# Attention phase: prompt scores for two heads at a time on half-height PE tiles, with a compact query buffer and four score slots

A Trainium2 kernel in raw Bass, reviewed for correctness before it was run.

## The reference

~~~python
import jax, jax.numpy as jnp
from jax import lax
import numpy as np
D_MODEL = 1024
BATCH = 1
SEQ = 1024
DEPTH = 1
DEC_BATCH = 8
DEC_SEQ = 16
PAST_LEN = 512
CHUNK = 64
LEFT_CHUNKS = 8
BAND_CHUNKS = LEFT_CHUNKS + 1
HEAD_DIM = 64
N_HEADS_A = 8
N_HEADS_B = 8
D_A = N_HEADS_A * HEAD_DIM
D_B = N_HEADS_B * HEAD_DIM
D_MIX = D_A + D_B
N_IDX_HEADS = 8
IDX_DIM = 32
TOPK_MAX = 256
MAX_REL = 128
N_REL = 2 * MAX_REL + 1
D_FF = 2816
ROPE_THETA = 10000.0
EPS = 1e-6
Q_BLOCK = 128
PROJ_SIZES = (D_A, D_A, D_A, D_B, D_B, D_B, N_IDX_HEADS * IDX_DIM, IDX_DIM, N_IDX_HEADS)
D_IN = sum(PROJ_SIZES)
kernel_name = "hybrid_chunk_band_dsa_streaming_step"
def _rmsnorm(x, g):
    xf = x.astype(jnp.float32)
    y = xf * lax.rsqrt(jnp.mean(xf * xf, axis=-1, keepdims=True) + EPS)
    return (y * g.astype(jnp.float32)).astype(x.dtype)
def _swiglu(h, wg, wu, wd):
    return (jax.nn.silu(h @ wg) * (h @ wu)) @ wd
def _macaron_ffn(x, g, wg, wu, wd):
    return x + 0.5 * _swiglu(_rmsnorm(x, g), wg, wu, wd)
def _rope(x, pos):
    half = x.shape[-1] // 2
    inv = ROPE_THETA ** (-jnp.arange(half, dtype=jnp.float32) / half)
    ang = pos.astype(jnp.float32)[:, None] * inv[None, :]
    cos, sin = jnp.cos(ang), jnp.sin(ang)
    if x.ndim == 4:
        cos, sin = cos[:, None, :], sin[:, None, :]
    xf = x.astype(jnp.float32)
    x1, x2 = xf[..., :half], xf[..., half:]
    return jnp.concatenate([x1 * cos - x2 * sin, x2 * cos + x1 * sin], axis=-1).astype(x.dtype)
def _mixer_inputs(x, pos, g, w_in):
    b, n, _ = x.shape
    p = _rmsnorm(x, g) @ w_in
    cuts = [int(c) for c in np.cumsum(PROJ_SIZES)[:-1]]
    qa, ka, va, qb, kb, vb, qi, ki, wi = jnp.split(p, cuts, axis=-1)
    hA = lambda t: t.reshape(b, n, N_HEADS_A, HEAD_DIM)
    hB = lambda t: t.reshape(b, n, N_HEADS_B, HEAD_DIM)
    qi = qi.reshape(b, n, N_IDX_HEADS, IDX_DIM)
    return (hA(qa), hA(ka), hA(va), _rope(hB(qb), pos), _rope(hB(kb), pos), hB(vb),
            _rope(qi, pos), _rope(ki, pos), wi)
def _rel_bias(rel_bias, dist):
    return rel_bias[:, jnp.clip(dist, -MAX_REL, MAX_REL) + MAX_REL].astype(jnp.float32)
def _band_attn_prompt(q, k, v, rel_bias):
    b, s, h, d = q.shape
    nc = s // CHUNK
    chunked = lambda t: t.reshape(b, nc, CHUNK, h, d)
    pad = ((0, 0), (LEFT_CHUNKS, 0), (0, 0), (0, 0), (0, 0))
    kc = jnp.pad(chunked(k), pad)
    vc = jnp.pad(chunked(v), pad)
    k_band = jnp.concatenate([kc[:, j:j + nc] for j in range(BAND_CHUNKS)], axis=2)
    v_band = jnp.concatenate([vc[:, j:j + nc] for j in range(BAND_CHUNKS)], axis=2)
    qi = jnp.arange(CHUNK)
    kj = jnp.arange(BAND_CHUNKS * CHUNK)
    dist = LEFT_CHUNKS * CHUNK + qi[:, None] - kj[None, :]
    bias = _rel_bias(rel_bias, dist)
    valid = (jnp.arange(nc)[:, None] + kj[None, :] // CHUNK) >= LEFT_CHUNKS
    sc = jnp.einsum('bcqhd,bckhd->bchqk', chunked(q), k_band).astype(jnp.float32) * (d ** -0.5)
    sc = jnp.where(valid[None, :, None, None, :], sc + bias[None, None], -jnp.inf)
    p = jax.nn.softmax(sc, axis=-1).astype(v.dtype)
    o = jnp.einsum('bchqk,bckhd->bcqhd', p, v_band)
    return o.reshape(b, s, h * d)
def _band_attn_sample(q, k_new, v_new, k_cache, v_cache, rel_bias):
    b, n, h, d = q.shape
    L = k_cache.shape[1]
    k = jnp.concatenate([k_cache, k_new], axis=1)
    v = jnp.concatenate([v_cache, v_new], axis=1)
    dist = (L + jnp.arange(n))[:, None] - jnp.arange(L + n)[None, :]
    sc = jnp.einsum('bqhd,bkhd->bhqk', q, k).astype(jnp.float32) * (d ** -0.5)
    sc = sc + _rel_bias(rel_bias, dist)[None]
    p = jax.nn.softmax(sc, axis=-1).astype(v.dtype)
    o = jnp.einsum('bhqk,bkhd->bqhd', p, v)
    return o.reshape(b, n, h * d)
def _dsa_attend(q, qi, wi, k, v, ki, adm, k_sel):
    isc = jax.nn.relu(jnp.einsum('bqhd,bsd->bqhs', qi, ki).astype(jnp.float32) * (IDX_DIM ** -0.5))
    isc = jnp.einsum('bqhs,bqh->bqs', isc, wi.astype(jnp.float32) * (N_IDX_HEADS ** -0.5))
    isc = jnp.where(adm, isc, -jnp.inf)
    _, idx = lax.top_k(isc, k_sel)
    valid = jnp.take_along_axis(jnp.broadcast_to(adm, isc.shape), idx, axis=-1)
    kg = jax.vmap(lambda kk, ii: kk[ii])(k, idx)
    vg = jax.vmap(lambda vv, ii: vv[ii])(v, idx)
    sc = jnp.einsum('bqhd,bqkhd->bqhk', q, kg).astype(jnp.float32) * (q.shape[-1] ** -0.5)
    sc = jnp.where(valid[:, :, None, :], sc, -jnp.inf)
    p = jax.nn.softmax(sc, axis=-1).astype(v.dtype)
    return jnp.einsum('bqhk,bqkhd->bqhd', p, vg)
def _dsa_prompt(q, k, v, qi, ki, wi, k_sel):
    b, s, h, d = q.shape
    nb = s // Q_BLOCK
    to_blocks = lambda t: jnp.moveaxis(t.reshape((b, nb, Q_BLOCK) + t.shape[2:]), 1, 0)
    key_chunk = jnp.arange(s) // CHUNK
    def block(args):
        qb, qib, wib, bi = args
        qpos = bi * Q_BLOCK + jnp.arange(Q_BLOCK)
        adm = key_chunk[None, :] <= (qpos // CHUNK)[:, None]
        return _dsa_attend(qb, qib, wib, k, v, ki, adm[None], k_sel)
    o = lax.map(block, (to_blocks(q), to_blocks(qi), to_blocks(wi), jnp.arange(nb)))
    return jnp.moveaxis(o, 0, 1).reshape(b, s, h * d)
def _dsa_sample(q, k_new, v_new, qi, ki_new, wi, k_cache, v_cache, ki_cache, k_sel):
    n = q.shape[1]
    k = jnp.concatenate([k_cache, k_new], axis=1)
    v = jnp.concatenate([v_cache, v_new], axis=1)
    ki = jnp.concatenate([ki_cache, ki_new], axis=1)
    adm = jnp.ones((1, n, k.shape[1]), dtype=bool)
    o = _dsa_attend(q, qi, wi, k, v, ki, adm, k_sel)
    return o.reshape(q.shape[0], n, -1)
def setup_inputs(seed: int = 0) -> dict:
    key = jax.random.key(seed)
    ks = jax.random.split(key, 20)
    f32 = jnp.float32
    nrm = lambda k, shape, scale: jax.random.normal(k, shape, f32) * scale
    a_len = min(LEFT_CHUNKS * CHUNK, PAST_LEN)
    return {
        "x_prompt": nrm(ks[0], (BATCH, SEQ, D_MODEL), 1.0),
        "x_sample": nrm(ks[1], (DEC_BATCH, DEC_SEQ, D_MODEL), 1.0),
        "cache_a_k": nrm(ks[2], (DEPTH, DEC_BATCH, a_len, N_HEADS_A, HEAD_DIM), 1.0),
        "cache_a_v": nrm(ks[3], (DEPTH, DEC_BATCH, a_len, N_HEADS_A, HEAD_DIM), 1.0),
        "cache_b_k": nrm(ks[4], (DEPTH, DEC_BATCH, PAST_LEN, N_HEADS_B, HEAD_DIM), 1.0),
        "cache_b_v": nrm(ks[5], (DEPTH, DEC_BATCH, PAST_LEN, N_HEADS_B, HEAD_DIM), 1.0),
        "cache_idx_k": nrm(ks[6], (DEPTH, DEC_BATCH, PAST_LEN, IDX_DIM), 1.0),
        "ffn1_norm": 1.0 + nrm(ks[7], (DEPTH, D_MODEL), 0.01),
        "ffn1_w_gate": nrm(ks[8], (DEPTH, D_MODEL, D_FF), D_MODEL ** -0.5),
        "ffn1_w_up": nrm(ks[9], (DEPTH, D_MODEL, D_FF), D_MODEL ** -0.5),
        "ffn1_w_down": nrm(ks[10], (DEPTH, D_FF, D_MODEL), D_FF ** -0.5),
        "mix_norm": 1.0 + nrm(ks[11], (DEPTH, D_MODEL), 0.01),
        "w_in": nrm(ks[12], (DEPTH, D_MODEL, D_IN), D_MODEL ** -0.5),
        "rel_bias": nrm(ks[13], (DEPTH, N_HEADS_A, N_REL), 0.1),
        "w_out": nrm(ks[14], (DEPTH, D_MIX, D_MODEL), D_MIX ** -0.5),
        "ffn2_norm": 1.0 + nrm(ks[15], (DEPTH, D_MODEL), 0.01),
        "ffn2_w_gate": nrm(ks[16], (DEPTH, D_MODEL, D_FF), D_MODEL ** -0.5),
        "ffn2_w_up": nrm(ks[17], (DEPTH, D_MODEL, D_FF), D_MODEL ** -0.5),
        "ffn2_w_down": nrm(ks[18], (DEPTH, D_FF, D_MODEL), D_FF ** -0.5),
        "final_norm": 1.0 + nrm(ks[19], (D_MODEL,), 0.01),
    }
def reference(x_prompt, x_sample, cache_a_k, cache_a_v, cache_b_k, cache_b_v, cache_idx_k,
              ffn1_norm, ffn1_w_gate, ffn1_w_up, ffn1_w_down, mix_norm, w_in, rel_bias, w_out,
              ffn2_norm, ffn2_w_gate, ffn2_w_up, ffn2_w_down, final_norm):
    s = x_prompt.shape[1]
    n = x_sample.shape[1]
    past = cache_b_k.shape[2]
    pos_p = jnp.arange(s)
    pos_s = past + jnp.arange(n)
    k_sel_p = min(TOPK_MAX, s // 4)
    k_sel_s = min(TOPK_MAX, (past + n) // 4)
    a_keep = min(LEFT_CHUNKS * CHUNK, s)
    yp, ys = x_prompt, x_sample
    akp, avp, bkp, bvp, ikp = [], [], [], [], []
    aks, avs, bks, bvs, iks = [], [], [], [], []
    for l in range(DEPTH):
        yp = _macaron_ffn(yp, ffn1_norm[l], ffn1_w_gate[l], ffn1_w_up[l], ffn1_w_down[l])
        qa, ka, va, qb, kb, vb, qi, ki, wi = _mixer_inputs(yp, pos_p, mix_norm[l], w_in[l])
        o_a = _band_attn_prompt(qa, ka, va, rel_bias[l])
        o_b = _dsa_prompt(qb, kb, vb, qi, ki, wi, k_sel_p)
        yp = yp + jnp.concatenate([o_a, o_b], axis=-1) @ w_out[l]
        yp = _macaron_ffn(yp, ffn2_norm[l], ffn2_w_gate[l], ffn2_w_up[l], ffn2_w_down[l])
        akp.append(ka[:, s - a_keep:])
        avp.append(va[:, s - a_keep:])
        bkp.append(kb)
        bvp.append(vb)
        ikp.append(ki)
        ys = _macaron_ffn(ys, ffn1_norm[l], ffn1_w_gate[l], ffn1_w_up[l], ffn1_w_down[l])
        qa, ka, va, qb, kb, vb, qi, ki, wi = _mixer_inputs(ys, pos_s, mix_norm[l], w_in[l])
        o_a = _band_attn_sample(qa, ka, va, cache_a_k[l], cache_a_v[l], rel_bias[l])
        o_b = _dsa_sample(qb, kb, vb, qi, ki, wi, cache_b_k[l], cache_b_v[l], cache_idx_k[l], k_sel_s)
        ys = ys + jnp.concatenate([o_a, o_b], axis=-1) @ w_out[l]
        ys = _macaron_ffn(ys, ffn2_norm[l], ffn2_w_gate[l], ffn2_w_up[l], ffn2_w_down[l])
        aks.append(ka)
        avs.append(va)
        bks.append(kb)
        bvs.append(vb)
        iks.append(ki)
    yp = _rmsnorm(yp, final_norm)
    ys = _rmsnorm(ys, final_norm)
    return (yp, ys,
            jnp.stack(akp), jnp.stack(avp), jnp.stack(bkp), jnp.stack(bvp), jnp.stack(ikp),
            jnp.stack(aks), jnp.stack(avs), jnp.stack(bks), jnp.stack(bvs), jnp.stack(iks))
_drawn_inputs = setup_inputs
def setup_inputs(seed=0):
    import zlib
    import numpy as np
    out = dict(_drawn_inputs(seed))
    spreads = {}
    factors = {'ffn1_norm': 6.085,
     'mix_norm': 4.82,
     'rel_bias': 8.0,
     'ffn2_norm': 37.512,
     'final_norm': 32.196,
     'cache_a_k': 7.082,
     'cache_a_v': 8.0,
     'cache_b_v': 2.819}
    for name, (base, spread) in spreads.items():
        noise = np.random.default_rng([zlib.crc32(name.encode()), seed]).standard_normal(out[name].shape)
        drawn = base * np.exp(spread * noise) if base else spread * noise
        out[name] = __import__('jax').numpy.asarray(drawn.astype(out[name].dtype))
    for name, factor in factors.items():
        out[name] = (out[name] * factor).astype(out[name].dtype)
    return out
~~~

## The kernel before

This version passed the check below.

Parts that the change does not touch are left out, as marked.

~~~python
from contextlib import ExitStack
import numpy as np
import concourse.bass as bass
from concourse import mybir
F32 = mybir.dt.float32
F32R = mybir.dt.float32r
BF16 = mybir.dt.bfloat16
ALU = mybir.AluOpType
ACT = mybir.ActivationFunctionType
AX = mybir.AxisListType
P = 128
D = 1024
KT = D // P
SEQ, DEC_B, DEC_S, PAST = 1024, 8, 16, 512
NP = SEQ // P
NT = NP + 1
ROWS = NT * P
FF = 2816
FB = 256
FSTEPS = FF // FB
CH = 3
NCH = NT // CH
CW = CH * P
H, HD = 8, 64
HT = H * HD // P
CHUNK, LEFT = 64, 8
IH, ID = 8, 32
TOPK = 256
SEL_S = min(TOPK, (PAST + DEC_S) // 4)
MAXREL = 128
BAND = LEFT * CHUNK + P
KS = PAST + DEC_S
N_QKV = 3 * H * HD
N_IDX = IH * ID + ID + IH
EPS = 1e-6
NEG = -1.0e30
GONE = -3.0e38
UNSEEN = -2.0e38
FIRST = 3.0e38
SBUF_START, SBUF_END = 16512, 229344
# ... lines 41 to 51 left out
class TileNorm:
    SLOTS = NT + 5
    SS, V, SD, R, A, B = range(6)
    def __init__(self, nc, ctx, tag, st, ident, g_dram, g_bc, junk, rows, out, turned=True):
        self.st, self.ident, self.g_dram, self.g_bc, self.junk = st, ident, g_dram, g_bc, junk
        self.rows, self.out = rows, out
        sem = lambda n: ctx.enter_context(nc.semaphore(f"{tag}_{n}"))
# ... lines 59 to 97 left out
    def hi(self, act, t, dst, xp):
        act.wait_ge(self.s_tr, t + 1)
        act.activation(dst, xp.rearrange("p (k c) -> p k c", k=KT), ACT.Copy).then_inc(self.s_hi, 1)
    def lo(self, dve, t, dst, hi, xp):
        dve.wait_ge(self.s_hi, t + 1)
# ... lines 103 to 109 left out
HALF = P // 2
BLOCK = ((0, 0), (1, 0), (1, 1))
C11, C22, C21 = range(3)
NOP = 7
B11, B21, B22, T1, T2, T3, T4 = range(NOP)
STEPS = FF // FB
PHASES = 2 * STEPS
CHUNK_T = ((0, 4), (4, NT))
SEQ_STEADY = [(0, 1), (0, 2), (0, 7), (1, 1), (1, 2), (0, 6), (1, 7), (1, 6), (0, 5), (1, 5), (0, 4), (0, 3), (1, 4), (1, 3)]
SEQ_ONE = (1, 2, 6, 7, 5, 3, 4)
UK = 2
UNITS = FF // P // UK
GT = 3
GROUPS = NT // GT
# ... lines 124 to 128 left out
class RowSums:
    def __init__(self, nc, ctx, tag, at):
# ... lines 131 to 133 left out
        sem = lambda n: ctx.enter_context(nc.semaphore(f"{tag}_{n}"))
# ... lines 135 to 148 left out
    def act_blocks_hi(self, act, t, xh):
        act.activation(self.x[:, t, 0, 0:2, :, :].rearrange("p o k c -> p (o k) c"), xh[:, :, 0:HALF], ACT.Copy).then_inc(self.s_hi, 1)
        act.activation(self.x[:, t, 0, B22, :, :], xh[:, 4:8, HALF:P], ACT.Copy).then_inc(self.s_hi, 1)
    def act_sums_hi(self, act, t):
        act.wait_ge(self.s_sum, 4 * t + 4)
        act.activation(self.x[:, t, 0, T1:NOP, :, :], self.f[t][:, T1:NOP, :, :], ACT.Copy).then_inc(self.s_shi, 1)
    def blocks_lo(self, eng, t, xh):
        hi = lambda a, b: self.x[:, t, 0, a:b, :, :].bitcast(F32)
# ... lines 157 to 164 left out
class GateUpWeights:
    BYTES = 8192 + 8192 + 4096 + 8192
    def __init__(self, nc, ctx, tag, at, w):
# ... lines 168 to 173 left out
        sem = lambda n: ctx.enter_context(nc.semaphore(f"{tag}_{n}"))
# ... lines 175 to 202 left out
    def act_lower_hi(self, act, n):
        act.wait_ge(self.s_raw, 16 * (n + 1))
        act.activation(self.bhi[:], self.raw[:, 4:8, :], ACT.Copy).then_inc(self.s_hi, 1)
    def act_first_hi(self, act, n):
        act.wait_ge(self.s_sum, 4 * n + 2)
        act.activation(self.part[:, 0:4, P:FB], self.raw[:, 0:4, 0:P], ACT.Copy).then_inc(self.s_hi, 1)
    def act_sums_hi(self, act, n):
        act.wait_ge(self.s_sum, 4 * n + 4)
        act.activation(self.shi[:], self.sum[:], ACT.Copy).then_inc(self.s_hi, 1)
    def dve_sums_lo(self, dve, n):
        dve.wait_ge(self.s_hi, 3 * n + 3)
        dve.tensor_tensor(self.slo[:, 0:2], self.sum[:, 0:2], self.shi[:, 0:2].bitcast(F32), ALU.subtract)
        dve.tensor_tensor(self.slo[:, 2:4], self.sum[:, 2:4], self.shi[:, 2:4].bitcast(F32), ALU.subtract).then_inc(self.s_slo, 1)
def ffn_phase(nc, tag, st, ident, x_rows, first, xhT, wg, wu, wd, g_next, hid, T, early, mid_of, store):
# ... lines 217 to 219 left out
    def lasting(name):
        mine.append(nc.alloc_semaphore(name))
        return mine[-1]
    with ExitStack() as ctx:
        sem = lambda n: lasting(f"{tag}_{n}") if first else ctx.enter_context(nc.semaphore(f"{tag}_{n}"))
        sb = lambda n, shape, dt, at: nc.alloc_sbuf_tensor_at(f"{tag}_{n}", shape, dt, offset=at)
        OPS = SBUF_START + 736
        GH0 = OPS + NT * 2 * NOP * 4 * HALF * 4
        UP = GH0 + 2 * ROWS * 4
        GH1 = UP + GateUpWeights.BYTES
        GATE = GH1 + 2 * ROWS * 4
        TMP = GATE + GateUpWeights.BYTES
# ... lines 232 to 236 left out
        A, B = OPS, SBUF_START + 736 + 10272 + NT * D * 4 + 3 * KT * N_IDX * 4
# ... lines 238 to 263 left out
        pX, pY, pV, pT = (ctx.enter_context(nc.psum_tensor(f"{tag}_p{n}", [P, 2, 512], F32)) for n in ("X", "Y", "V", "T"))
# ... lines 265 to 275 left out
        OPENING = [(0, 0), (1, 0), (0, 1), (1, 1)] if first else [(0, 0), (0, 1)]
        STEADY = 2 if first else 1
# ... lines 278 to 294 left out
        N = [(t1 - t0) * HALF for t0, t1 in CHUNK_T]
# ... lines 296 to 298 left out
        NQ = GROUPS * UNITS
# ... lines 300 to 313 left out
        def _(sp):
# ... lines 315 to 333 left out
            def load_unit(q):
                k0, gi = UK * (q % UNITS), q // UNITS
                if q >= 3:
                    sp.wait_ge(s_dlo, q - 1)
                sp.dma_start(raw_d[slot(q)][:], wd_v[:, k0:k0 + UK, :]).then_inc(s_unit_in[slot(q)], 16)
                stored(sp, q % UNITS - 1)
                stored(sp, q % UNITS)
                sp.dma_start(raw_h[slot(q)][:], hid_v[:, k0:k0 + UK, gi * GT * P:(gi + 1) * GT * P]).then_inc(s_unit_in[slot(q)], 16)
            def load_rows(gi):
                for t in range(gi * GT, (gi + 1) * GT):
# ... lines 344 to 377 left out
        def _(pool):
# ... lines 379 to 412 left out
            else:
                for i in range(4):
                    pool.wait_ge(s_put[i], 16 * len(range(i, NT, 4)))
        def act_copy(act, p, i, c):
            f, half = BLOCK[i]
            dst = half_rows(gh[p // 2 % 2], f, half, c) if p % 2 == 0 else by_tile(tu[c][:, i, :])
            act.wait_ge(s_prod, done[p, c, (1, 6, 5)[i]])
            act.activation(dst, by_tile(pX[:, c, 0:N[c]]), ACT.Copy).then_inc(s_copy, 1)
        def act_silu_11(act, p, c):
            a = half_rows(gh[p // 2 % 2], 0, 0, c)
# ... lines 423 to 460 left out
        def act_split(act, q):
            act.wait_ge(s_unit_in[slot(q)], 32 * ((q + 1) // 2 if q else 1))
            if q >= 3:
                unit_done(act, q - 2)
            act.activation(d_hi[slot(q)][:], raw_d[slot(q)][:], ACT.Copy).then_inc(s_dhi, 1)
            act.activation(h_hi[slot(q)][:], raw_h[slot(q)][:], ACT.Copy).then_inc(s_dhi, 1)
        def act_split_rows(act, t):
            if not store:
# ... lines 469 to 503 left out
        TURN_AT, SPLIT_AT = (3, 5, 7), (4, 6, 8)
        SLOTS_1 = 9
        LAST = NT - GT
# ... lines 507 to 670 left out
        def _(dve):
            def scale(t):
                if t >= 2:
                    dve.wait_ge(n0.s_tr, t - 1)
# ... lines 675 to 871 left out
EARLY = 16
KEYS_AT, PAIRS_AT = 5, (8, 48, 91)
WC = 256
NCHUNK = 2 * N_QKV // WC
IDX_AT = 2 * N_QKV
IC = 4 * ID
SELB_AT = [P * t * (t + 1) // 2 for t in range(NP + 1)]
class EarlyWeights:
    def __init__(self, nc, ctx, at, w_in):
# ... lines 881 to 884 left out
        self.s_raw, self.s_hi, self.s_lo = (ctx.enter_context(nc.semaphore(f"w_{n}")) for n in ("loaded", "hi", "split"))
    def sp(self, sp):
        sp.dma_start(self.raw[:], self.w_in.rearrange("a (k p) n -> p (a k) n", p=P)[:, :, IDX_AT:IDX_AT + N_IDX]).then_inc(self.s_raw, 16)
    def act(self, act):
        act.wait_ge(self.s_raw, 16)
        act.activation(self.hi[:], self.raw[:], ACT.Copy).then_inc(self.s_hi, 1)
    def dve(self, dve):
        dve.wait_ge(self.s_hi, 1)
# ... lines 893 to 898 left out
def wi_phase(nc, at_x, at, xT, ident, selb, late_acc, pre, stale, w_in, rel_bias, urel, cos, sin, cache_idx, proj, idx_p, idx_s):
# ... lines 900 to 904 left out
    with ExitStack() as ctx:
        sem = lambda n: ctx.enter_context(nc.semaphore(f"{tag}_{n}"))
# ... lines 907 to 937 left out
        pw = [ctx.enter_context(nc.psum_tensor(f"{tag}_pw{i}", [P, 512], F32)) for i in range(3)]
        ps = [ctx.enter_context(nc.psum_tensor(f"{tag}_ps{i}", [P, D], F32)) for i in range(2)]
# ... lines 940 to 955 left out
        TILES = list(range(TOPK // P, NP))
        PAIRS = [TILES[i:i + 2] for i in range(0, len(TILES), 2)]
# ... lines 958 to 1000 left out
        def act_hi(act, c, slot, w):
            act.wait_ge(s_raw, 16 * c + 16)
            if not (isinstance(c, int) and c < 2):
                act.wait_ge(s_grp, NT * c - NT)
            act.activation(w_hi[slot][:, :, 0:w], raw[:, :, 0:w], ACT.Copy).then_inc(s_whi, 1)
        def act_unit(act, key, dst, src_cols, func, scale):
            u = unit_of[key]
            act.wait_ge(s_pf, u + 1)
            act.activation(dst, ps[u % 2][:, 0:src_cols] if len(dst.shape) == 2 else
                           ps[u % 2][:, 0:src_cols].rearrange("p (h c) -> p h c", c=P), func, scale=scale).then_inc(s_pd, 1)
        def act_index(act, key):
            if key == "keys":
# ... lines 1013 to 1034 left out
        def act_evac(act, c, slot, k):
            if not (isinstance(k, int) and k == 0):
                act.wait_ge(s_put[slot], 16 * k)
            for t in range(NT):
                act.wait_ge(s_grp, NT * c + t + 1)
                act.activation(stage[slot][:, t, :], pw[t % 3][:, 0:WC], ACT.Copy).then_inc(s_ev, 1)
                for key in after_group.get(NT * c - NT + t, ()) if isinstance(c, int) else ():
                    act_index(act, key)
# ... lines 1043 to 1049 left out
        def _(act):
            for t in range(NT):
                act.wait_ge(s_grp, t + 1)
                act.activation(idx[:, t, :], pw[t % 3][:, 0:N_IDX], ACT.Copy).then_inc(s_ev, 1)
                if t == 2:
                    act_hi(act, 1, 1, WC)
# ... lines 1056 to 1150 left out
        def _(dve):
# ... lines 1152 to 1156 left out
            x = idx[:, :, 0:9 * ID].rearrange("p t (h f) -> p t h f", f=ID)
            rotate(dve, x, rx_i, cs_t[:, :, 0:HD // 2:2], sn_t[:, :, 0:HD // 2:2], s_ich, 0).then_inc(s_ich, 1)
            dve.wait_ge(s_ich, 3)
            dve.sem_inc(s_idx, 1)
# ... lines 1161 to 1275 left out
FAR = BAND - 2 * MAXREL
NEAR = BAND - FAR
SHARE = 2.6
def attn_plan():
    heads = [(x, t, h) for x in range(2) for t in range(NP) for h in range(H)]
    tiles = [(x, t) for x in range(2) for t in range(NP)]
    plan = [("prep", 0, 0), ("score", 0), ("score", 1)]
    for g, (x, t, h) in enumerate(heads):
        n = tiles.index((x, t))
        if h == 4 and n + 1 < len(tiles):
            plan.append(("prep",) + tiles[n + 1])
        plan.append(("turn", g))
        if g + 2 < len(heads):
            plan.append(("score", g + 2))
        if g >= 1:
            plan.append(("value", g - 1))
        if h == 2 and n >= 1:
            plan.append(("out",) + tiles[n - 1])
    plan += [("value", len(heads) - 1), ("out",) + tiles[-1]]
    return heads, plan
def sample_plan(n):
    plan = [("keys", 0), ("keys", 1), ("score", 0)]
    for s in range(n):
# ... lines 1299 to 1311 left out
def attn_phase(nc, at, ident, selb, acc, proj, urel, caches, oT_hi, oT_lo, outs):
    tag = "t"
    proj_v = proj.rearrange("(t p) n -> p t n", p=P)
    FW = H * HD
    with ExitStack() as ctx:
        sem = lambda n: ctx.enter_context(nc.semaphore(f"{tag}_{n}"))
        keep = Plan(nc, tag, at)
        keep.at += 4 * SEQ
        acc6 = Plan(nc, tag, SBUF_END - 4 * ROWS)("acc6", [P, SEQ - P], F32)
        sc = keep("sc", [P, 3, D], F32)
        m8 = keep("m8", [P, 8], F32)
        at_bias = keep.at
        bias = keep("bias", [P, H, BAND], F32)
        pT = keep("pT", [P, 2, D], F32)
        osb = keep("osb", [P, 2, FW], F32)
        small = keep("small", [P, 2, 8], F32)
        sums = keep("sums", [P, 2, H], F32)
        rec = keep("rec", [P, 2, H], F32)
        flip_s = keep("flip_s", [P, H, DEC_S], F32)
        at_big = keep.at
        rows = keep("rows", [P, 2, FW], F32)
        qT = keep("qT", [P, 2, H, P], F32)
        kT, v = [None, None], [None, None]
        kT[0], v[0] = keep("kT0", [P, HT, SEQ], F32), keep("v0", [P, NP, FW], F32)
        rel = Plan(nc, tag, keep.at)
        kT[1], v[1] = keep("kT1", [P, HT, SEQ], F32), keep("v1", [P, NP, FW], F32)
        raw = rel("raw", [P, H, NEAR], F32)
        flip = rel("flip", [P, P], F32)
        assert rel.at <= keep.at
        assert keep.at <= SBUF_END - 2 * KT * ROWS * 4
        smp = Plan(nc, tag, at_big)
# ... lines 1343 to 1355 left out
        ps = [ctx.enter_context(nc.psum_tensor(f"{tag}_ps{i}", [P, D], F32)) for i in range(2)]
        pt = [ctx.enter_context(nc.psum_tensor(f"{tag}_pt{i}", [P, 512], F32)) for i in range(2)]
        po = ctx.enter_context(nc.psum_tensor(f"{tag}_po", [P, 512], F32))
        pm = ctx.enter_context(nc.psum_tensor(f"{tag}_pm", [P, 512], F32))
# ... lines 1360 to 1376 left out
        NH = len(heads)
        NTT = 2 * NP
# ... lines 1379 to 1413 left out
                order += [(("k",) + e[1:], 0), (("q",) + e[1:], 0)]
            elif e[0] == "out":
                order += [(("o",) + e[1:], 1)]
        order += [((("sk", "sq")[j], x), 0) for x in range(2) for j in range(2)]
        order += [(("so", s), 1) for s in range(len(items))]
        for key, by in order:
            use(key, by)
        keys_in_order = [k for k, _ in order]
        def sc_of(g, a, b):
            return sc[:, g % 3, a:b]
        def in_halves(a):
            return a.rearrange("p (h c) -> p h c", h=2)
        def both_halves(g):
            return in_halves(ps[g % 2][:])[:, :, 0:KS // 2]
        def pe_misc(pe, key):
            m = misc[key]
            if m:
                prev = keys_in_order[m - 1]
                pe.wait_ge(s_ma, m)
                if lo_n[prev]:
                    pe.wait_ge(s_ml, lo_n[prev])
# ... lines 1435 to 1437 left out
        def _(sp):
# ... lines 1439 to 1457 left out
            for dst, c, r0, r1 in outs:
                sp.dma_start(dst, proj[r0:r1, c:c + FW]).then_inc(s_out, 16)
            sp.wait_ge(s_t, units[NH - 1][-1][0] + 1)
            sp.wait_ge(s_o, NH)
            for h in range(H):
                sp.dma_start(raw_s[h * DEC_S:(h + 1) * DEC_S, :],
# ... lines 1464 to 1467 left out
            def cached_keys(s):
                x, b = items[s]
                if s >= 2:
                    sp.wait_ge(s_t, kunits[s - 2][-1] + 1)
                sp.dma_start(kc[s % 2][:], caches[x][0][0, b].rearrange("(k p) h d -> p k (h d)", p=P)).then_inc(s_kc[s % 2], 16)
            def cached_values(s):
                x, b = items[s]
                if s >= 2:
                    sp.wait_ge(s_o, NH + s - 1)
                sp.dma_start(vc[s % 2][:], caches[x][1][0, b].rearrange("(k p) h d -> p k (h d)", p=P)).then_inc(s_vc[s % 2], 16)
                r = SEQ + b * DEC_S
                sp.dma_start(vn[s % 2][:], proj[r:r + DEC_S, x * N_QKV + 2 * FW:x * N_QKV + 3 * FW]).then_inc(s_vc[s % 2], 16)
            cached_keys(0)
            for s in range(len(items)):
                if s + 1 < len(items):
                    cached_keys(s + 1)
                cached_values(s)
            sp.wait_ge(s_out, 16 * len(outs))
        @block.gpsimd
        def _(pool):
            pool.memset(flip[:], 0.0).then_inc(s_flip, 1)
            pool.memset(flip_s[:], 0.0).then_inc(s_flip, 1)
            pool.wait_ge(s_flip, 2)
            pool.affine_select(out=flip[:], in_=flip[:], compare_op=ALU.not_equal, fill=1.0, base=1 - P,
                               pattern=[[1, P]], channel_multiplier=1).then_inc(s_flip, 1)
            pool.affine_select(out=flip_s[:], in_=flip_s[:], compare_op=ALU.not_equal, fill=1.0, base=1 - DEC_S,
                               pattern=[[-DEC_S, H], [1, DEC_S]], channel_multiplier=1).then_inc(s_flip, 1)
            pool.memset(qT[:], 0.0).then_inc(s_zero, 1)
            for i in range(2):
                pool.wait_ge(s_be[i], 1)
            pool.tensor_copy(bias[:, :, 0:FAR], bias[:, :, FAR:FAR + 1].broadcast_to([P, H, FAR])).then_inc(s_far, 1)
            pool.wait_ge(s_far, 1)
            pool.memset(bias[CHUNK:P, :, 0:CHUNK], NEG).then_inc(s_far, 1)
            pool.wait_ge(s_o, NH)
            pool.wait_ge(s_mf, misc[("o", 1, NP - 1)] + 1)
            for i in range(2):
                pool.memset(bd[i][:], 0.0).then_inc(s_zero, 1)
            pool.memset(rep[:], 0.0).then_inc(s_rep, 1)
            pool.wait_ge(s_rep, 1)
            pool.affine_select(out=rep[:], in_=rep[:], compare_op=ALU.not_equal, fill=1.0, base=0,
                               pattern=[[-DEC_S, DEC_B], [0, H], [-1, DEC_S]], channel_multiplier=1).then_inc(s_rep, 1)
            for s, (x, b) in enumerate(items):
                bs = slice(b * DEC_S, (b + 1) * DEC_S)
                pool.wait_ge(s_ma, misc[("sq", x)] + 1)
                if s >= 2:
                    pool.wait_ge(s_s, NH + s - 1)
                else:
                    pool.wait_ge(s_zero, 3)
                bv = bd[s % 2][:].rearrange("p (f c) -> p f c", c=5 * DEC_S * 2)
                for j, (dst, src) in enumerate(((kTs[s % 2][:, :, PAST:KS], snT[:, x, 0, :, bs]),
                                                (bv[0:HD, :, 0:DEC_S], snT[0:HD, x, 1, :, bs]),
                                                (bv[HD:P, :, DEC_S:2 * DEC_S], snT[HD:P, x, 1, :, bs]))):
                    pool.tensor_copy(dst, src).then_inc(s_bd, 1)
                    pool.wait_ge(s_bd, 3 * s + j + 1)
        def diag(r):
            a = pm[r * HD:(r + 1) * HD, 0:DEC_S]
            return bass.AP(a.tensor, a.offset + r * DEC_S, [list(a.ap[0]), [P + 2 * DEC_S, HT], [1, DEC_S]])
        def dve_out(dve, key, n):
# ... lines 1526 to 1529 left out
            dve.tensor_tensor(osb[:, n % 2, :].rearrange("p (h d) -> p h d", d=HD), po[:].rearrange("p (h d) -> p h d", d=HD),
                              rec[:, n % 2, :].unsqueeze(2).broadcast_to([P, H, HD]), ALU.mult).then_inc(s_os, 1)
        tiles_of = [(x, t) for x in range(2) for t in range(NP)]
        @block.vector
        def _(dve):
            dve.wait_ge(s_flipped, 1)
            dve.tensor_copy(bias[:, 0:H // 2, FAR:BAND], ps[0][:].rearrange("p (h c) -> p h c", c=NEAR)).then_inc(s_be[0], 1)
            dve.wait_ge(s_be[0], 1)
            dve.wait_ge(s_be[1], 1)
# ... lines 1539 to 1560 left out
            for e in plan:
                if e[0] == "score":
                    g = e[1]
                    x, t, h = heads[g]
                    n = P * blocks_of(x, t)[1]
                    if (x, t, h) == (1, 0, 0):
                        assert halves[0][0] == NP - 1
                    if x == 1 and t >= NP - 2 and h == 0:
                        assert t == NP - 2 or not halves
                        dve.wait_ge(s_sel, n_sel[0])
                    if (x, t, h) == (0, 2, 0):
                        dve.wait_ge(s_far, 2)
                    dve.wait_ge(s_s, g + 1)
                    if g >= 3:
                        dve.wait_ge(s_t, units[g - 3][-1][0] + 1)
                    if g >= 4:
                        dve.wait_ge(s_p, g - 3)
                    b = bias[:, h, BAND - n:BAND] if x == 0 else selb[:, SELB_AT[t]:SELB_AT[t] + n]
                    dve.tensor_tensor_reduce(out=sc_of(g, 0, n), in0=ps[g % 2][:, 0:n], in1=b, scale=1.0, scalar=GONE,
                                             op0=ALU.add, op1=ALU.max, accum_out=small[:, 0, g % 4:g % 4 + 1]).then_inc(s_mx, 1)
                    dve.wait_ge(s_mx, g + 1)
                    dve.tensor_scalar(small[:, 1, g % 4:g % 4 + 1], small[:, 0, g % 4:g % 4 + 1], -1.0, None, ALU.mult).then_inc(s_sc, 1)
                    done += n // P
                    while halves and (n_halves - len(halves) + 1) * todo <= n_halves * done:
                        select_half()
                elif e[0] == "turn":
                    for u, b0, nb in units[e[1]]:
                        if by_dve[u]:
                            dve.wait_ge(s_t, u + 1)
                            if e[1] >= 2:
                                dve.wait_ge(s_o, e[1] - 1)
                            dve.tensor_copy(pT[:, e[1] % 2, b0 * P:(b0 + nb) * P], pt[u % 2][:, 0:nb * P]).then_inc(s_pt[1], 1)
                elif e[0] == "value" and heads[e[1]][2] == H - 1:
                    n = e[1] // H
                    dve.wait_ge(s_o, e[1] + 1)
                    dve_out(dve, None, n)
                elif e[0] == "out":
                    m = misc[("o",) + e[1:]]
                    ts = slice(e[2] * P, (e[2] + 1) * P)
                    dve.wait_ge(s_ma, m + 1)
                    fs = slice(e[1] * HT, (e[1] + 1) * HT)
                    dve.tensor_tensor(oT_lo[:, fs, ts], pm[:].rearrange("p (f c) -> p f c", c=P),
                                      oT_hi[:, fs, ts].bitcast(F32), ALU.subtract).then_inc(s_ml, 1)
            dve.wait_ge(s_flipped, 3)
            dve.tensor_copy(bias_s[:, FAR:KS], ps[0][:, 0:KS - FAR]).then_inc(s_be[0], 1)
            dve.wait_ge(s_be[0], 2)
            dve.tensor_copy(bias_s[:, 0:FAR], bias_s[:, FAR:FAR + 1].broadcast_to([P, FAR])).then_inc(s_mask, 1)
            dve.wait_ge(s_mask, 2)
            for e, s, x, b in splan:
                g, n = NH + s, NTT + s
                if e == "keys":
                    for f, u in enumerate(kunits[s]):
                        if by_dve[u]:
                            dve.wait_ge(s_t, u + 1)
                            dve.tensor_copy(kTs[s % 2][:, f, 0:PAST], pt[u % 2][:]).then_inc(s_pt[1], 1)
                elif e == "score":
                    dve.wait_ge(s_s, g + 1)
                    if x == 0:
                        dve.wait_ge(s_t, (units[NH - 3 + s][-1][0] if s < 3 else punits[s - 3][-1]) + 1)
                        dve.tensor_tensor_reduce(out=in_halves(sc_of(g, 0, KS)), in0=both_halves(g), in1=in_halves(bias_s[:]), scale=1.0, scalar=GONE,
                                                 op0=ALU.add, op1=ALU.max, accum_out=small[:, 0, g % 4:g % 4 + 1]).then_inc(s_mx, 1)
                    else:
                        dve.tensor_reduce(out=small[:, 0, g % 4:g % 4 + 1], in_=both_halves(g), axis=AX.XY, op=ALU.max).then_inc(s_mx, 1)
                    dve.wait_ge(s_mx, g + 1)
                    dve.tensor_scalar(small[:, 1, g % 4:g % 4 + 1], small[:, 0, g % 4:g % 4 + 1], -1.0, None, ALU.mult).then_inc(s_sc, 1)
                elif e == "turn":
                    for j, u in enumerate(punits[s]):
                        if by_dve[u]:
                            dve.wait_ge(s_t, u + 1)
                            dve.wait_ge(s_o, g - 1)
                            if j == 0:
# ... lines 1632 to 1641 left out
                else:
                    m = misc[("so", s)]
                    dve.wait_ge(s_ma, m + 1)
                    cs = slice(SEQ + b * DEC_S, SEQ + (b + 1) * DEC_S)
                    fs = slice(x * HT, (x + 1) * HT)
                    for r in range(2):
                        i = dve.tensor_tensor(oT_lo[r * HD:(r + 1) * HD, fs, cs], diag(r),
                                              oT_hi[r * HD:(r + 1) * HD, fs, cs].bitcast(F32), ALU.subtract)
                    i.then_inc(s_ml, 1)
        def act_exp(act, g, n, src, total):
            act.wait_ge(s_sc, g + 1)
            act.activation(sc_of(g, 0, n) if len(src.shape) == 2 else in_halves(sc_of(g, 0, n)), src, ACT.Exp, bias=small[:, 1, g % 4:g % 4 + 1], accum_out=total).then_inc(s_p, 1)
        @block.scalar
        def _(act):
            act.wait_ge(s_zero, 1)
            for e in plan:
                if e[0] == "prep":
                    x, t = e[1:]
                    n = x * NP + t
                    act.wait_ge(s_mf, misc[("k", x, t)] + 1)
                    act.activation(kT[x][:, :, t * P:(t + 1) * P], pm[:].rearrange("p (f c) -> p f c", c=P), ACT.Copy).then_inc(s_ma, 1)
                    act.wait_ge(s_mf, misc[("q", x, t)] + 1)
                    if n >= 2:
                        act.wait_ge(s_s, (n - 1) * H)
                    for r in range(2):
                        i = act.activation(qT[r * HD:(r + 1) * HD, n % 2, r::2, :],
                                           pm[r * HD:(r + 1) * HD, :].rearrange("p (f c) -> p f c", c=P), ACT.Copy, scale=HD ** -0.5)
                    i.then_inc(s_ma, 1)
                    if n == 0:
                        act.wait_ge(s_flipped, 2)
                        act.activation(bias[:, H // 2:H, FAR:BAND], ps[1][:].rearrange("p (h c) -> p h c", c=NEAR), ACT.Copy).then_inc(s_be[1], 1)
                elif e[0] == "score":
                    g = e[1]
                    x, t, h = heads[g]
                    n = P * blocks_of(x, t)[1]
                    if h == 0 and g >= 2 * H:
                        act.wait_ge(s_rc, g // H - 1)
                    act_exp(act, g, n, sc_of(g, 0, n), sums[:, (g // H) % 2, h:h + 1])
                elif e[0] == "turn":
                    for u, b0, nb in units[e[1]]:
                        if not by_dve[u]:
                            act.wait_ge(s_t, u + 1)
                            if e[1] >= 2:
                                act.wait_ge(s_o, e[1] - 1)
                            act.activation(pT[:, e[1] % 2, b0 * P:(b0 + nb) * P], pt[u % 2][:, 0:nb * P], ACT.Copy).then_inc(s_pt[0], 1)
                elif e[0] == "out":
                    m = misc[("o",) + e[1:]]
                    act.wait_ge(s_mf, m + 1)
                    act.activation(oT_hi[:, e[1] * HT:(e[1] + 1) * HT, e[2] * P:(e[2] + 1) * P],
                                   pm[:].rearrange("p (f c) -> p f c", c=P), ACT.Copy).then_inc(s_ma, 1)
            for x in range(2):
                for j in range(2):
                    act.wait_ge(s_mf, misc[(("sk", "sq")[j], x)] + 1)
                    act.activation(snT[:, x, j, :, :], pm[:].rearrange("p (f c) -> p f c", c=P), ACT.Copy,
                                   scale=HD ** -0.5 if j else 1.0).then_inc(s_ma, 1)
            act.wait_ge(s_rc, NTT)
            for e, s, x, b in splan:
                g = NH + s
                if e == "keys":
                    for f, u in enumerate(kunits[s]):
                        if not by_dve[u]:
                            act.wait_ge(s_t, u + 1)
                            act.activation(kTs[s % 2][:, f, 0:PAST], pt[u % 2][:], ACT.Copy).then_inc(s_pt[0], 1)
                elif e == "score":
                    if s >= H:
                        act.wait_ge(s_rc, NTT + s - H + 1)
                    if x == 1:
                        act.wait_ge(s_t, punits[s - 3][-1] + 1)
                    act_exp(act, g, KS, sc_of(g, 0, KS) if x == 0 else both_halves(g), sums[:, 0, s % H:s % H + 1])
                elif e == "turn":
                    for j, u in enumerate(punits[s]):
                        if not by_dve[u]:
                            act.wait_ge(s_t, u + 1)
                            act.wait_ge(s_o, g - 1)
                            if j == 0:
                                act.activation(pT[:, s % 2, 0:PAST], pt[u % 2][:], ACT.Copy).then_inc(s_pt[0], 1)
                            else:
                                act.activation(pT[0:DEC_S, s % 2, PAST:PAST + P], pt[u % 2][0:DEC_S, 0:P], ACT.Copy).then_inc(s_pt[0], 1)
                elif e == "out":
                    act.wait_ge(s_mf, misc[("so", s)] + 1)
                    cs = slice(SEQ + b * DEC_S, SEQ + (b + 1) * DEC_S)
                    for r in range(2):
                        i = act.activation(oT_hi[r * HD:(r + 1) * HD, x * HT:(x + 1) * HT, cs], diag(r), ACT.Copy)
                    i.then_inc(s_ma, 1)
        def wait_turned(pe, u):
            pe.wait_ge(s_pt[by_dve[u]], by_dve[0:u + 1].count(by_dve[u]))
        def pe_turn(pe, u, blocks):
            if u >= 2:
                wait_turned(pe, u - 2)
            for dst, src in blocks:
                last = pe.transpose(dst, src, ident[:])
            last.then_inc(s_t, 1)
        def pe_rows(pe, key, src):
            out = pe_misc(pe, key)
# ... lines 1736 to 1739 left out
        def _(pe):
            for e in plan:
# ... lines 1742 to 1749 left out
                        pe.wait_ge(s_flip, 4)
                        for i in range(2):
                            for j in range(2):
                                h2 = 4 * i + 2 * j
                                last = pe.matmul(ps[i][:, j * 512:(j + 1) * 512], flip[:],
                                                 raw[:, h2:h2 + 2, :].rearrange("p h c -> p (h c)"), start=True, stop=True)
                            last.then_inc(s_flipped, 1)
                        for i in range(2):
                            pe.wait_ge(s_be[i], 1)
                elif e[0] == "score":
                    g = e[1]
                    x, t, h = heads[g]
                    k0, nb = blocks_of(x, t)
                    if h == 0:
                        pe.wait_ge(s_ma, misc[("q", x, t)] + 1)
                    if g >= 2:
                        pe.wait_ge(s_mx, g - 1)
                    for c in range(0, nb, 4):
                        c1 = min(c + 4, nb)
                        last = pe.matmul(ps[g % 2][:, c * P:c1 * P], qT[:, (x * NP + t) % 2, h, :],
                                         kT[x][:, h // 2, (k0 + c) * P:(k0 + c1) * P], start=True, stop=True)
                    last.then_inc(s_s, 1)
                elif e[0] == "turn":
                    g = e[1]
                    pe.wait_ge(s_p, g + 1)
                    for u, b0, nb in units[g]:
                        pe_turn(pe, u, [(pt[u % 2][:, j * P:(j + 1) * P], sc_of(g, (b0 + j) * P, (b0 + j + 1) * P)) for j in range(nb)])
                elif e[0] == "value":
                    g = e[1]
                    x, t, h = heads[g]
                    k0, nb = blocks_of(x, t)
# ... lines 1781 to 1794 left out
            pe.wait_ge(s_bias, 16 * (H + 1))
            pe.wait_ge(s_mx, NH)
            pe.matmul(ps[0][:, 0:KS - FAR], flip_s[:].rearrange("p h q -> p (h q)"), raw_s[:], start=True, stop=True).then_inc(s_flipped, 1)
            pe.wait_ge(s_be[0], 2)
            pe.wait_ge(s_sr, 64)
# ... lines 1800 to 1802 left out
            for e, s, x, b in splan:
# ... lines 1804 to 1808 left out
                elif e == "score":
                    pe.wait_ge(s_bd, 3 * s + 3)
                    for u in kunits[s][-2:]:
                        wait_turned(pe, u)
                    pe.wait_ge(s_mx, g - 1)
                    if x == 1:
                        pe.wait_ge(s_p, g - 1)
                        if b == 0:
                            pe.wait_ge(s_rep, 2)
                    for c0, c1 in ((0, KS // 2), (KS // 2, KS)):
# ... lines 1819 to 1822 left out
                        if x == 1:
                            last = pe.matmul(out, rep[:, b, :, :].rearrange("p h q -> p (h q)"),
                                             selb[:, SELB_AT[NP] + c0:SELB_AT[NP] + c1], start=False, stop=True)
                    last.then_inc(s_s, 1)
                elif e == "turn":
                    pe.wait_ge(s_p, g + 1)
# ... lines 1829 to 1832 left out
                elif e == "value":
# ... lines 1834 to 1837 left out
                    for k in range(PAST // P):
                        pe.matmul(po[:], pT[:, s % 2, k * P:(k + 1) * P], vc[s % 2][:, k, :], start=k == 0, stop=False)
                    pe.matmul(po[:], pT[0:DEC_S, s % 2, PAST:PAST + P], vn[s % 2][:], start=False, stop=True).then_inc(s_o, 1)
                else:
                    pe.wait_ge(s_os, NTT + s + 1)
                    pe_rows(pe, ("so", s), osb[:, (NTT + s) % 2, :])
def wo_phase(nc, at, x_sb, x_mid, x_two, w_out, T, xhT, st, ident, g_next):
    tag = "o"
    w_v = w_out.rearrange("a (k p) n -> p (a k) n", p=P)
    with ExitStack() as ctx:
        sem = lambda n: ctx.enter_context(nc.semaphore(f"{tag}_{n}"))
# ... lines 1849 to 1857 left out
        py = [ctx.enter_context(nc.psum_tensor(f"{tag}_py{i}", [P, 512], F32)) for i in range(4)]
        xp = ctx.enter_context(nc.psum_tensor(f"{tag}_xp", [P, 4, 512], F32))
# ... lines 1860 to 1883 left out
        def _(act):
            for k in range(KT):
                act.wait_ge(s_raw[k % 2], 16 * (k // 2 + 1))
                act.activation(w_hi[k][:], raw[k % 2][:], ACT.Copy).then_inc(s_hi, 1)
            for t in range(TileNorm.SLOTS):
                if 0 <= t - 4 < NT:
# ... lines 1890 to 1942 left out
def run_phases(nc, outer, i, o):
# ... lines 1944 to 1953 left out
    T = top("T_hi", [P, KT, ROWS], F32R), top("T_lo", [P, KT, ROWS], F32R)
    dram = lambda n, s: nc.dram_tensor(n, s, F32, kind="Internal").ap()
# ... lines 1956 to 1958 left out
    with ExitStack() as ctx:
        s_id = outer.enter_context(nc.semaphore("ident_step"))
# ... lines 1961 to 1976 left out
    FW = H * HD
# ... lines 1978 to 1989 left out
_INS = ["x_prompt", "x_sample", "cache_a_k", "cache_a_v", "cache_b_k", "cache_b_v", "cache_idx_k",
        "ffn1_norm", "ffn1_w_gate", "ffn1_w_up", "ffn1_w_down", "mix_norm", "w_in", "rel_bias", "w_out",
        "ffn2_norm", "ffn2_w_gate", "ffn2_w_up", "ffn2_w_down", "final_norm"]
_OUTS = [("y_prompt", (1, SEQ, D)), ("y_sample", (DEC_B, DEC_S, D)),
# ... lines 1994 to 1998 left out
def rope_tables():
    half = HD // 2
    inv = np.power(np.float32(10000.0), -np.arange(half, dtype=np.float32) / np.float32(half)).astype(np.float32)
    pos = np.concatenate([np.arange(SEQ), PAST + np.tile(np.arange(DEC_S), DEC_B)]).astype(np.float32)
    angle = (pos[:, None] * inv[None, :]).astype(np.float32)
    return np.cos(angle), np.sin(angle)
def kernel(**inputs):
# ... lines 2006 to 2009 left out
    for name in _INS:
        a = np.ascontiguousarray(inputs[name])
        arrays[f"in_{name}"] = a
        ins[name] = nc.dram_tensor(f"in_{name}", a.shape, mybir.dt.from_np(a.dtype), kind="ExternalInput").ap()
    for name, a in zip(("rope_cos", "rope_sin"), rope_tables()):
        arrays[f"in_{name}"] = a
        ins[name] = nc.dram_tensor(f"in_{name}", a.shape, F32, kind="ExternalInput").ap()
    for name, shape in _OUTS:
        outs[name] = nc.dram_tensor(f"out_{name}", shape, F32, kind="ExternalOutput").ap()
# ... lines 2019 to 2022 left out
~~~

## The change

The prompt score matmuls used zero-padded queries, so each head streamed all 128 contraction rows although a head has only 64 features. The change stores the transposed queries two heads per 128 partitions and issues the even head on rows 0–63 and the odd head on rows 64–127, into `ps[0]` and `ps[1]`, so the two matmuls can overlap in the array. The plan emits scores in pairs. `sc` grows to four slots to hold the extra score in flight, paid for by halving `qT`, and the zero fill of `qT` goes away.

~~~diff
--- before.py
+++ after.py
@@ -1283,11 +1283,11 @@
     for g, (x, t, h) in enumerate(heads):
         n = tiles.index((x, t))
         if h == 4 and n + 1 < len(tiles):
             plan.append(("prep",) + tiles[n + 1])
+        if g % 2 == 0 and g + 2 < len(heads):
+            plan += [("score", g + 2), ("score", g + 3)]
         plan.append(("turn", g))
-        if g + 2 < len(heads):
-            plan.append(("score", g + 2))
         if g >= 1:
             plan.append(("value", g - 1))
         if h == 2 and n >= 1:
             plan.append(("out",) + tiles[n - 1])
@@ -1317,9 +1317,9 @@
         sem = lambda n: ctx.enter_context(nc.semaphore(f"{tag}_{n}"))
         keep = Plan(nc, tag, at)
         keep.at += 4 * SEQ
         acc6 = Plan(nc, tag, SBUF_END - 4 * ROWS)("acc6", [P, SEQ - P], F32)
-        sc = keep("sc", [P, 3, D], F32)
+        sc = keep("sc", [P, 4, D], F32)
         m8 = keep("m8", [P, 8], F32)
         at_bias = keep.at
         bias = keep("bias", [P, H, BAND], F32)
         pT = keep("pT", [P, 2, D], F32)
@@ -1329,9 +1329,9 @@
         rec = keep("rec", [P, 2, H], F32)
         flip_s = keep("flip_s", [P, H, DEC_S], F32)
         at_big = keep.at
         rows = keep("rows", [P, 2, FW], F32)
-        qT = keep("qT", [P, 2, H, P], F32)
+        qT = keep("qT", [P, 2, HT, P], F32)
         kT, v = [None, None], [None, None]
         kT[0], v[0] = keep("kT0", [P, HT, SEQ], F32), keep("v0", [P, NP, FW], F32)
         rel = Plan(nc, tag, keep.at)
         kT[1], v[1] = keep("kT1", [P, HT, SEQ], F32), keep("v1", [P, NP, FW], F32)
@@ -1419,9 +1419,9 @@
         for key, by in order:
             use(key, by)
         keys_in_order = [k for k, _ in order]
         def sc_of(g, a, b):
-            return sc[:, g % 3, a:b]
+            return sc[:, g % 4, a:b]
         def in_halves(a):
             return a.rearrange("p (h c) -> p h c", h=2)
         def both_halves(g):
             return in_halves(ps[g % 2][:])[:, :, 0:KS // 2]
@@ -1491,9 +1491,8 @@
             pool.affine_select(out=flip[:], in_=flip[:], compare_op=ALU.not_equal, fill=1.0, base=1 - P,
                                pattern=[[1, P]], channel_multiplier=1).then_inc(s_flip, 1)
             pool.affine_select(out=flip_s[:], in_=flip_s[:], compare_op=ALU.not_equal, fill=1.0, base=1 - DEC_S,
                                pattern=[[-DEC_S, H], [1, DEC_S]], channel_multiplier=1).then_inc(s_flip, 1)
-            pool.memset(qT[:], 0.0).then_inc(s_zero, 1)
             for i in range(2):
                 pool.wait_ge(s_be[i], 1)
             pool.tensor_copy(bias[:, :, 0:FAR], bias[:, :, FAR:FAR + 1].broadcast_to([P, H, FAR])).then_inc(s_far, 1)
             pool.wait_ge(s_far, 1)
@@ -1511,9 +1510,9 @@
                 pool.wait_ge(s_ma, misc[("sq", x)] + 1)
                 if s >= 2:
                     pool.wait_ge(s_s, NH + s - 1)
                 else:
-                    pool.wait_ge(s_zero, 3)
+                    pool.wait_ge(s_zero, 2)
                 bv = bd[s % 2][:].rearrange("p (f c) -> p f c", c=5 * DEC_S * 2)
                 for j, (dst, src) in enumerate(((kTs[s % 2][:, :, PAST:KS], snT[:, x, 0, :, bs]),
                                                 (bv[0:HD, :, 0:DEC_S], snT[0:HD, x, 1, :, bs]),
                                                 (bv[HD:P, :, DEC_S:2 * DEC_S], snT[HD:P, x, 1, :, bs]))):
@@ -1570,11 +1569,10 @@
                         dve.wait_ge(s_sel, n_sel[0])
                     if (x, t, h) == (0, 2, 0):
                         dve.wait_ge(s_far, 2)
                     dve.wait_ge(s_s, g + 1)
-                    if g >= 3:
-                        dve.wait_ge(s_t, units[g - 3][-1][0] + 1)
                     if g >= 4:
+                        dve.wait_ge(s_t, units[g - 4][-1][0] + 1)
                         dve.wait_ge(s_p, g - 3)
                     b = bias[:, h, BAND - n:BAND] if x == 0 else selb[:, SELB_AT[t]:SELB_AT[t] + n]
                     dve.tensor_tensor_reduce(out=sc_of(g, 0, n), in0=ps[g % 2][:, 0:n], in1=b, scale=1.0, scalar=GONE,
                                              op0=ALU.add, op1=ALU.max, accum_out=small[:, 0, g % 4:g % 4 + 1]).then_inc(s_mx, 1)
@@ -1615,9 +1613,9 @@
                             dve.tensor_copy(kTs[s % 2][:, f, 0:PAST], pt[u % 2][:]).then_inc(s_pt[1], 1)
                 elif e == "score":
                     dve.wait_ge(s_s, g + 1)
                     if x == 0:
-                        dve.wait_ge(s_t, (units[NH - 3 + s][-1][0] if s < 3 else punits[s - 3][-1]) + 1)
+                        dve.wait_ge(s_t, (units[NH - 4 + s][-1][0] if s < 4 else punits[s - 4][-1]) + 1)
                         dve.tensor_tensor_reduce(out=in_halves(sc_of(g, 0, KS)), in0=both_halves(g), in1=in_halves(bias_s[:]), scale=1.0, scalar=GONE,
                                                  op0=ALU.add, op1=ALU.max, accum_out=small[:, 0, g % 4:g % 4 + 1]).then_inc(s_mx, 1)
                     else:
                         dve.tensor_reduce(out=small[:, 0, g % 4:g % 4 + 1], in_=both_halves(g), axis=AX.XY, op=ALU.max).then_inc(s_mx, 1)
@@ -1652,9 +1650,8 @@
             act.wait_ge(s_sc, g + 1)
             act.activation(sc_of(g, 0, n) if len(src.shape) == 2 else in_halves(sc_of(g, 0, n)), src, ACT.Exp, bias=small[:, 1, g % 4:g % 4 + 1], accum_out=total).then_inc(s_p, 1)
         @block.scalar
         def _(act):
-            act.wait_ge(s_zero, 1)
             for e in plan:
                 if e[0] == "prep":
                     x, t = e[1:]
                     n = x * NP + t
@@ -1662,12 +1659,9 @@
                     act.activation(kT[x][:, :, t * P:(t + 1) * P], pm[:].rearrange("p (f c) -> p f c", c=P), ACT.Copy).then_inc(s_ma, 1)
                     act.wait_ge(s_mf, misc[("q", x, t)] + 1)
                     if n >= 2:
                         act.wait_ge(s_s, (n - 1) * H)
-                    for r in range(2):
-                        i = act.activation(qT[r * HD:(r + 1) * HD, n % 2, r::2, :],
-                                           pm[r * HD:(r + 1) * HD, :].rearrange("p (f c) -> p f c", c=P), ACT.Copy, scale=HD ** -0.5)
-                    i.then_inc(s_ma, 1)
+                    act.activation(qT[:, n % 2, :, :], pm[:].rearrange("p (f c) -> p f c", c=P), ACT.Copy, scale=HD ** -0.5).then_inc(s_ma, 1)
                     if n == 0:
                         act.wait_ge(s_flipped, 2)
                         act.activation(bias[:, H // 2:H, FAR:BAND], ps[1][:].rearrange("p (h c) -> p h c", c=NEAR), ACT.Copy).then_inc(s_be[1], 1)
                 elif e[0] == "score":
@@ -1705,9 +1699,9 @@
                 elif e == "score":
                     if s >= H:
                         act.wait_ge(s_rc, NTT + s - H + 1)
                     if x == 1:
-                        act.wait_ge(s_t, punits[s - 3][-1] + 1)
+                        act.wait_ge(s_t, punits[s - 4][-1] + 1)
                     act_exp(act, g, KS, sc_of(g, 0, KS) if x == 0 else both_halves(g), sums[:, 0, s % H:s % H + 1])
                 elif e == "turn":
                     for j, u in enumerate(punits[s]):
                         if not by_dve[u]:
@@ -1755,21 +1749,24 @@
                                                  raw[:, h2:h2 + 2, :].rearrange("p h c -> p (h c)"), start=True, stop=True)
                             last.then_inc(s_flipped, 1)
                         for i in range(2):
                             pe.wait_ge(s_be[i], 1)
-                elif e[0] == "score":
+                elif e[0] == "score" and e[1] % 2 == 0:
                     g = e[1]
                     x, t, h = heads[g]
                     k0, nb = blocks_of(x, t)
                     if h == 0:
                         pe.wait_ge(s_ma, misc[("q", x, t)] + 1)
                     if g >= 2:
-                        pe.wait_ge(s_mx, g - 1)
+                        pe.wait_ge(s_mx, g)
                     for c in range(0, nb, 4):
                         c1 = min(c + 4, nb)
-                        last = pe.matmul(ps[g % 2][:, c * P:c1 * P], qT[:, (x * NP + t) % 2, h, :],
-                                         kT[x][:, h // 2, (k0 + c) * P:(k0 + c1) * P], start=True, stop=True)
-                    last.then_inc(s_s, 1)
+                        for r in range(2):
+                            rs = slice(r * HD, (r + 1) * HD)
+                            last = pe.matmul(ps[r][:, c * P:c1 * P], qT[rs, (x * NP + t) % 2, h // 2, :],
+                                             kT[x][rs, h // 2, (k0 + c) * P:(k0 + c1) * P], start=True, stop=True)
+                            if c1 == nb:
+                                last.then_inc(s_s, 1)
                 elif e[0] == "turn":
                     g = e[1]
                     pe.wait_ge(s_p, g + 1)
                     for u, b0, nb in units[g]:
~~~

## The check

The check is the build for the chip, then a run in the instruction-level simulator with its race detector on. The run must end, and the outputs must be finite and agree with the reference within bounds. The ways it can end:

A. it passes
B. a data race: two accesses to the same memory (SBUF, PSUM or DRAM) that nothing orders, a PSUM bank conflict among them
C. a semaphore race: a wait that different increments can meet, or an increment or clear that is not ordered with a wait and can change what the wait sees
D. deadlock or hang: instructions wait on each other for ever, whether the build finds the cycle, the simulator stops, or the run times out
E. NaN or inf turns up in an output or on the way
F. wrong values: finite, but they differ from the reference by more than the check allows
G. a read of memory that was never written or still holds another tile's data, or an access out of bounds
H. the build refuses the kernel: no space, an operand or instruction that the hardware rules do not allow, or a check of the builder such as low-precision accumulation
I. the chip stops the program with an error

## The review, before the run

**Layout of the pair.** The `pm` view `"p (f c) -> p f c"` puts head 2f on partitions 0–63 and head 2f+1 on 64–127. The old code scattered these to `r::2`; the new code keeps them together. The matmul reads `qT[rs, ..., h // 2, :]` and `kT[x][rs, h // 2, ...]`, both starting at 0 or 64. `g` even means `h` even, so r=0 is head g into `ps[0]` and r=1 is head g+1 into `ps[1]`, which matches `ps[g % 2]` on the DVE. All 128 partitions of `qT` are written by one activation, so dropping the memset leaves no unwritten read.

**PSUM.** The Trainium skill's PSUM page says different row tiles must not write one bank at once. Each `ps` is two banks, and the r=0 and r=1 matmuls always use different ones. `pe.wait_ge(s_mx, g)` means scores 0..g-1 are reduced, so both halves are free. The DVE may read `ps[0]` while r=1 still writes `ps[1]`; those are different banks.

**`s_s`.** There is one increment per head, only when `c1 == nb`, r=0 before r=1 in PE order. This holds for one chunk (nb ≤ 4) and for two. `s_s >= g + 1` therefore still means head g is complete. The `qT` rewrite waits for `(n - 1) * H`, all scores through tile n-2.

**`sc` and `small`, four slots.** The DVE waits for turn g-4 on `s_t` and for `s_p >= g - 3`, which is exp g-4. Scores 0..3 use fresh slots. In the sample part, s<4 waits on `units[NH - 4 + s]` and later ones on `punits[s - 4]`. NH = 128 is a multiple of 4, so slots continue in step. For x=0 there, turn g-4 itself waited for exp g-4, so `small` is free. For x=1 the PE waits for `s_p >= g - 1`.

**Deadlock.** At even g, score g+2 on the PE needs reductions g and g+1, both from plan step g-2. The DVE's score g+3 needs turn g-1, which the PE issues at step g-1. That turn needs exp g-1, and any PSUM unit it reuses was copied out at an earlier step. ACT and DVE copies of turn g need value g-2, from step g-1. Each of these edges goes to an earlier step, or forward within one in PE→DVE→ACT order. Prep comes at h=4, and the next tile's first pair at h=6.

**Plan coverage.** Pairs 0/1 open the plan and g=124 adds 126/127, so there are 128 scores. Score order is unchanged, so `done`, the `select_half` points and the assert at `(1, 0, 0)` behave as before. Order among preps and outs is unchanged, so `misc` numbers hold.

**`s_zero`.** The two `bd` memsets remain and the pool's wait is now 2. The ACT wait that needed the `qT` fill is gone.

**Space.** `sc` gains 4096 bytes per partition and `qT` goes from 8192 to 4096, so `keep.at` ends where it did. `at_big` moves up 4096 bytes, and the sample buffers of `smp` start there. They lose that much unless their limit has room. The visible shapes suggest roughly 80 KB in total, some of it probably over the dead bias region at `at_bias`. The placement is not shown.

**PE dispatch.** Odd scores now miss the branch `e[0] == "score" and e[1] % 2 == 0`. If the last branch of that loop is a bare `else` for "out", they would land in it and break the build. The DVE and ACT prompt loops test "out" explicitly, but this PE branch is not shown.

**Numerics.** The 64 dropped products were exact zeros, so sums stay fp32-equivalent.

The least trusted place is the shifted `smp` plan, with the unseen tail of the PE loop next. Both would fail at build. No ordering fault was found in the visible code.

A 69%, B 5%, C 2%, D 4%, E 1%, F 3%, G 2%, H 13%, I 1%

Forecast: A

## The result

The version passed the check. It also gave the right result on a Trainium2 chip.

## Which parts matter

Each of these was run through the same check:

- the change without its part at lines 1495 to 1515 (from `pool.memset(qT[:], 0.0).then_inc(s_zero, 1)`) of the kernel before: failed with a data race ("RaceCondition: Single-core race (core 0) / WRITE(t_qT_13273) without proper synchronization with prior op WRITE(t_qT_13273) which is Pool instruction #241, but this WRITE is only synchronized with Pool instructions through #236. / Prior Instruction I-13459 :  PL Memset out=[dt.float32@t_qT_13273_set:[[1024, 128], [1, 1024]]] mode=Const constant=0  update:S[t_zeroed]++1")
- the change without its part at lines 1574 to 1619 (from `if g >= 3:`) of the kernel before: passed the check
- the change without its part at lines 1709 to 1771 (from `act.wait_ge(s_t, punits[s - 3][-1] + 1)`) of the kernel before: was refused by the build ("IndexError: index 4 for dimension 2 is out of range [0, 4) for [128, 2, 4, 128]. Note bass does not support negative indexing. /   line 1936, in program: run_phases(nc, outer, i, o) /   line 1978, in run_phases: attn_phase(nc, at_x, ident, selb, late_acc, proj, urel,")

## Why

Everything rests on pairing heads 2f and 2f+1. There are 2 × 8 × 8 = 128 heads, and H = 8 is even, so a pair never crosses a tile. Both heads share one `qT` slot and one `blocks_of` result.

**Query buffer.** The old matmul read all 128 partitions of a slot holding one head, so the other head's half had to be zero. The new one reads only `qT[rs, ..., h // 2, :]`, and one activation fills all 128 partitions from `pm`. Nothing unwritten is read, so the fill is not needed.

Fill and wait had to go together. With the Pool memset put back and `act.wait_ge(s_zero, 1)` still gone, the check reported a race: a write to `t_qT` unordered with that memset. The only other writer of `qT` in the printed code is the ACT copy. The wait `s_zero >= 2` fits the two remaining `bd` memsets.

Shape and reader also belong together. With `qT` at HT = 4 planes and the old matmul indexing by `h`, the build stopped with `IndexError: index 4 for dimension 2 is out of range [0, 4)`.

**Score banks.** A pair writes both `ps[0]` and `ps[1]`, so `pe.wait_ge(s_mx, g)` must cover reductions 0 to g-1. The old `g - 1` would cover only through g-2. At g = 2 the pair directly follows pair 0/1 on the PE, so the DVE's read of head 1 in `ps[1]` would be unordered with the new r=1 matmul. From g = 4 on, value g-4 stands between the pairs. It reads the copies of turn g-4, which ACT and DVE make after exp g-1 and reduction g-1, so a wait for those copies would order the read as well; the waits of that branch are not printed. That slip was not run.

**Increments.** With `if c1 == nb`, each head adds one to `s_s`, the even head first. So `s_s >= g + 1` keeps its meaning for the DVE, and `(n - 1) * H` keeps its meaning for the ACT rewrite of a `qT` slot.

**Score slots.** Slot g % 4 was last read by turn g-4, and `dve.wait_ge(s_t, units[g - 4][-1][0] + 1)` waits for it. The sample part continues in step because it numbers its scores g = NH + s and waits for the turn four back.

The run that kept the old g-3 waits on the DVE also passed. Turns rise in order, so a wait for turn g-3 contains the one for g-4. It closes no cycle either. At even g the DVE's score g+3 then waits for turn g. In PE order that turn follows the pair's matmuls and needs exp g, whose score was in step g-2. The looser wait is therefore not needed for correctness; it lets the DVE start a score sooner.

**Deadlock.** In an even step g the PE issues scores g+2 and g+3, then turn g. The pair waits for reductions g and g+1, which the DVE does in step g-2. The DVE's score g+3 waits for turn g-1, which the PE issues in step g-1. The run ended, which agrees.

**Space and dispatch.** `sc` grows by 4096 bytes and `qT` shrinks by 4096, so `keep.at` ends where it was. The build accepted the shifted sample buffers, and odd scores caused no trouble in the PE loop.

**Not settled.** No run changed `s_mx`, the `s_s` placement or the slot count by itself; those rest on the code and the pass of the whole. Whether three score slots would suffice was not run. No timing is shown, so the intended overlap is unmeasured.

## On a chip

The Trainium skill's TensorE page says matmuls on different row groups run concurrently and complete in program order; the pair relies on that order for `s_s`, and on its own code for keeping r=0 in `ps[0]` and r=1 in `ps[1]`, which are different banks. The run on a Trainium2 chip gave the right result, so no fault in the values was seen there. Whether the pair overlaps enough to save time is shown by nothing here.

## The review in hindsight

The forecast was right, and the deciding step was re-deriving each wait under the new order: "`pe.wait_ge(s_mx, g)` means scores 0..g-1 are reduced, so both halves are free", together with the slot count of four carried into the sample part. Its reason there, that 128 is a multiple of 4, was not needed: the slot and the wait both follow g.

The `qT` paragraph was also sound. It showed by coverage that the fill could go, and the `s_zero` paragraph noted that the ACT wait went with it. The run with the fill restored and that wait absent raced, so the two belong together.

The places it trusted least, the shifted `smp` plan and the tail of the PE loop, depended on lines not printed, and both turned out fine. Giving 13% to a refused build was reasonable on what could be read.

One thing it left unasked is whether the looser g-4 wait was needed or only safe. It proved it safe, and the run with the old DVE waits shows it was not required.

## What to carry to other kernels

When work that was issued singly is issued in pairs, recompute every wait that guards a buffer the pair now fills at once, and check that completion counts still rise once per item in the same order. When a zero fill is removed, first show that every byte still read is written elsewhere before the read. Then move the fill and the waits that ordered it together, after checking what else those waits ordered: with the fill kept and its wait gone, the race detector stopped this kernel. When a buffer's shape shrinks, change each index into it in the same step.
